# A change to a kernel

A Trainium2 kernel in raw Bass. Each change is traced through the code before it is run; then its result is given, and at the end why.

## The inputs

From the reference program:

~~~python
D_MODEL = 1024
BATCH = 1
SEQ = 1024
DEPTH = 1
DEC_BATCH = 8
DEC_SEQ = 8
PAST_LEN = 8192
PAGE_SIZE = 128
H_A = 4
DK_A = 128
DV_A = 256
W_A_QK = H_A * DK_A
W_A_V = H_A * DV_A
H_B = 8
DK_B = 128
DV_B = 128
W_B_QK = H_B * DK_B
W_B_V = H_B * DV_B
CONV_W = 4
C_CONV = 2 * W_B_QK + W_B_V
D_FF = 4 * D_MODEL
PLE_DIM = 256
MLSTM_CHUNK = 64
GDN_CHUNK = 64
EPS = 1e-6
F_BIAS_LO = 3.0
F_BIAS_HI = 6.0
IN_SIZES = (W_A_QK, W_A_QK, W_A_V, H_A, H_A, W_A_V, C_CONV, H_B, H_B, W_B_V, D_MODEL, D_MODEL)
N_IN = sum(IN_SIZES)
kernel_name = 'hybrid_mlstm_gdn_decode_step'
_drawn_inputs = setup_inputs
def setup_inputs(seed: int = 0) -> dict:
    key = jax.random.key(seed)
    ks = jax.random.split(key, 32)
    f32 = jnp.float32
    def nrm(k, shape, s):
        return (s * jax.random.normal(k, shape, dtype=f32)).astype(f32)
    dt = jnp.exp(jax.random.uniform(ks[16], (DEPTH, H_B), minval=math.log(1e-3), maxval=math.log(1e-1), dtype=f32))
    return {
        'x_prompt': nrm(ks[0], (BATCH, SEQ, D_MODEL), 1.0),
        'x_sample': nrm(ks[1], (DEC_BATCH, DEC_SEQ, D_MODEL), 1.0),
        'p_prompt': nrm(ks[2], (DEPTH, BATCH, SEQ, PLE_DIM), 1.0),
        'p_sample': nrm(ks[3], (DEPTH, DEC_BATCH, DEC_SEQ, PLE_DIM), 1.0),
        'state_mlstm_C': nrm(ks[4], (DEPTH, DEC_BATCH, H_A, DK_A, DV_A), 0.5),
        'state_mlstm_n': nrm(ks[5], (DEPTH, DEC_BATCH, H_A, DK_A), 0.5),
        'state_mlstm_m': 1.0 + nrm(ks[6], (DEPTH, DEC_BATCH, H_A), 0.5),
        'state_gdn_S': nrm(ks[7], (DEPTH, DEC_BATCH, H_B, DK_B, DV_B), 0.3),
        'state_gdn_conv': nrm(ks[8], (DEPTH, DEC_BATCH, CONV_W - 1, C_CONV), 1.0),
        'g_mix': 1.0 + nrm(ks[9], (DEPTH, D_MODEL), 0.05),
        'w_in': nrm(ks[10], (DEPTH, D_MODEL, N_IN), D_MODEL ** -0.5),
        'b_igate': nrm(ks[11], (DEPTH, H_A), 0.1),
        'b_fgate': jnp.linspace(F_BIAS_LO, F_BIAS_HI, H_A, dtype=f32)[None, :] + nrm(ks[12], (DEPTH, H_A), 0.1),
        'g_norm_a': 1.0 + nrm(ks[13], (DEPTH, W_A_V), 0.05),
        'conv_w': nrm(ks[14], (DEPTH, CONV_W, C_CONV), CONV_W ** -0.5),
        'a_log': jnp.log(jax.random.uniform(ks[15], (DEPTH, H_B), minval=1.0, maxval=16.0, dtype=f32)),
        'dt_bias': dt + jnp.log(-jnp.expm1(-dt)),
        'g_norm_b': 1.0 + nrm(ks[17], (DEPTH, DV_B), 0.05),
        'w_pa': nrm(ks[18], (DEPTH, W_A_V, D_MODEL), W_A_V ** -0.5),
        'w_pb': nrm(ks[19], (DEPTH, W_B_V, D_MODEL), W_B_V ** -0.5),
        'w_out': nrm(ks[20], (DEPTH, D_MODEL, D_MODEL), D_MODEL ** -0.5),
        'g_ffn': 1.0 + nrm(ks[21], (DEPTH, D_MODEL), 0.05),
        'w_up': nrm(ks[22], (DEPTH, D_MODEL, D_FF), D_MODEL ** -0.5),
        'w_down': nrm(ks[23], (DEPTH, D_FF, D_MODEL), D_FF ** -0.5),
        'g_ple': 1.0 + nrm(ks[24], (DEPTH, D_MODEL), 0.05),
        'w_pg': nrm(ks[25], (DEPTH, D_MODEL, D_MODEL), D_MODEL ** -0.5),
        'w_pp': nrm(ks[26], (DEPTH, PLE_DIM, D_MODEL), PLE_DIM ** -0.5),
        'g_final': 1.0 + nrm(ks[27], (D_MODEL,), 0.05),
    }
def setup_inputs(seed=0):
    import zlib
    import numpy as np
    out = dict(_drawn_inputs(seed))
    spreads = {}
    factors = {'g_norm_a': 3.872, 'g_norm_b': 3.759, 'g_ple': 30.338}
    for name, (base, spread) in spreads.items():
        noise = np.random.default_rng([zlib.crc32(name.encode()), seed]).standard_normal(out[name].shape)
        drawn = base * np.exp(spread * noise) if base else spread * noise
        out[name] = __import__('jax').numpy.asarray(drawn.astype(out[name].dtype))
    for name, factor in factors.items():
        out[name] = (out[name] * factor).astype(out[name].dtype)
    return out
~~~

## The kernel

This version passes the check below. Parts that the changes do not touch are left out, as marked.

~~~python
from contextlib import ExitStack
from math import log
import concourse.bass as bass
from concourse import mybir
F32 = mybir.dt.float32
F32R = mybir.dt.float32r
ALU = mybir.AluOpType
ACT = mybir.ActivationFunctionType
AX_X = mybir.AxisListType.X
P = 128
D = 1024
KT = D // P
SEQ = 1024
NB, NS = 8, 8
T = SEQ + NB * NS
L = 128
NC = SEQ // L
NCH = NC + 1
TP = NCH * L
GROUPS = [(0, 384), (384, 384), (768, T - 768)]
NG = len(GROUPS)
H_A, DK, DV_A = 4, 128, 256
H_B, DV_B = 8, 128
# ... lines 24 to 33 left out
O_Q, O_K, O_V = 0, 512, 1024
# ... lines 35 to 38 left out
class Event:
    def __init__(self, sem, per=1):
        self.sem, self.per = sem, per
# ... lines 42 to 46 left out
def wait(eng, ev, turn, n):
    eng.wait_ge(ev.sem, ev.at(turn, n))
class Chain:
    def __init__(self, eng, sem, per=0):
        self.eng, self.sem, self.per, self.turn, self.n = eng, sem, per, 0, 0
    def start(self, turn):
        self.turn, self.n = turn, 0
    def __call__(self, ins):
        self.n += 1
        ins.then_inc(self.sem, 1)
        self.eng.wait_ge(self.sem, self.turn * self.per + self.n)
    def end(self):
        assert self.n == self.per, (self.n, self.per)
class Banks:
    def __init__(self, tensors, slots, sem, name):
        self.tensors, self.slots = tensors, {s: i for i, s in enumerate(slots)}
        nb = len(tensors)
        self.uses = [len(range(b, len(slots), nb)) for b in range(nb)]
        self.full = [sem(f"{name}_full{b}") for b in range(nb)]
        self.took = [sem(f"{name}_taken{b}") for b in range(nb)]
# ... lines 67 to 83 left out
    def filled(self, ins, slot):
        ins.then_inc(self.full[self.slots[slot] % len(self.tensors)], 1)
    def read(self, eng, turn, slot):
        b, n = self._at(turn, slot)
        eng.wait_ge(self.full[b], n + 1)
        return self.tensors[b]
    def taken(self, eng, turn, slot):
        b, n = self._at(turn, slot)
        eng.wait_ge(self.took[b], n + 1)
    def release(self, ins, slot):
        ins.then_inc(self.took[self.slots[slot] % len(self.tensors)], 1)
# ... lines 95 to 103 left out
    return ap.unsqueeze(1).to_broadcast([ap.shape[0], n, ap.shape[1]])
# ... lines 105 to 142 stand in the diff
            for i, (a, b) in enumerate(passes):
# ... lines 144 to 158 left out
def build(nc, x_prompt, x_sample, p_prompt, p_sample, state_C, state_n, state_m, state_S, state_conv, g_mix, w_in,
# ... lines 160 to 172 left out
    def event(name, per=1):
        return Event(sem(name), per)
    def landed(name, per=1):
        return Landed(sem(name), per)
    def scratch(name, shape):
        return nc.dram_tensor(name, shape, F32, kind="Internal").ap()
    def sbuf_in(stack):
        return lambda name, shape, dt=F32: stack.enter_context(nc.sbuf_tensor(name, shape, dt))
# ... lines 181 to 186 left out
    win = w_in[0]
    with ctx:
        ctx.enter_context(nc.allow_non_contiguous_dma(reason="small vectors, loaded once"))
        keep = sbuf_in(ctx)
        psum = [ctx.enter_context(nc.psum_tensor(f"bank{b}", [P, 512], F32)) for b in range(8)]
# ... lines 192 to 211 left out
        with ExitStack() as alias:
# ... lines 213 to 218 stand in the diff
        def prologue():
            with ExitStack() as st:
                sb = sbuf_in(st)
# ... lines 222 to 225 left out
                ssq, rs = sb("ssq", [P, NCH]), sb("rs", [P, NCH])
# ... lines 227 to 244 left out
                def raw_copy(eng, half, c, copy):
                    w = rows(c)
                    eng.wait_ge(s_tr[half], c + 1)
# ... lines 248 to 251 left out
                with nc.Block() as block:
                    @block.sync
                    def _(sp):
# ... lines 255 to 262 left out
                        for o, n, q in GATES:
                            sp.dma_start(gwr[:, :, q:q + n], win[:, o:o + n].rearrange("(k p) n -> p k n", p=P)).then_inc(s_w, 16)
# ... lines 265 to 269 left out
                    def _(pool):
# ... lines 271 to 273 left out
                        pool.memset(lnq[:], -0.5 * log(DK)).then_inc(s_const, 1)
# ... lines 275 to 293 left out
                    def _(pe):
# ... lines 295 to 336 left out
                    def _(act):
# ... lines 338 to 383 left out
                    def _(dve):
# ... lines 385 to 428 left out
        def gates(sb):
# ... lines 430 to 451 left out
            s_y, s_i = sem("gate_y"), sem("gate_i_moved")
# ... lines 453 to 466 left out
            class gate:
# ... lines 468 to 476 left out
                def moves(sp):
                    sp.wait_ge(s_y, NG)
                    sp.dma_start(IR[RF:RF + H_A, :], Y[RI:RI + H_A, :]).then_inc(s_i, 16)
                def stores(sp):
                    sp.wait_ge(s_m, 5)
                    sp.dma_start(m_prompt.rearrange("a b h -> h (a b)"), MLAST[RF:RF + H_A, NC - 1:NC]).then_inc(s_rows, 16)
                    sp.dma_start(m_sample[0].rearrange("b h -> h b"), MLAST[RF:RF + H_A, NC:16]).then_inc(s_rows, 16)
# ... lines 484 to 488 left out
                    sp.dma_start(ROWS_A[:, 0, :], R[3][RF:RF + H_A, :]).then_inc(s_rows, 16)
                    sp.dma_start(ROWS_A[:, 1, :], R[3][RB:RB + H_A, :]).then_inc(s_rows, 16)
                    sp.dma_start(DECS_A, DEC[RF:RF + H_A, :]).then_inc(s_rows, 16)
# ... lines 492 to 513 left out
                def product(pe):
                    for g, (o, w) in enumerate(GROUPS):
                        if g == 2:
                            pe.wait_ge(s_y, 1)
                        for k in range(KT):
                            for i, (x, y) in enumerate(((GWL, hhi), (GWH, hlo), (GWH, hhi))):
# ... lines 520 to 527 stand in the diff
                    for c in range(NCH):
# ... lines 529 to 535 left out
                def softplus(act):
                    act.wait_ge(s_b, 64)
                    act.activation(coef[RA:RA + 32, :], coef[RA:RA + 32, :], ACT.Exp).then_inc(s_coef, 1)
                    act.wait_ge(s_y, NG)
                    act.activation(A[:], Y[:], ACT.Abs).then_inc(s_act, 1)
                    act.wait_ge(s_act, 1)
                    act.activation(A[:], A[:], ACT.Exp, scale=-1.0).then_inc(s_act, 1)
# ... lines 543 to 548 left out
                def cumulated(act):
# ... lines 550 to 552 left out
                    act.activation(R[2][RF:RF + 32, 0:T], M[RF:RF + 32, :], ACT.Exp, scale=-1.0).then_inc(s_exp, 1)
# ... lines 554 to 562 left out
                def columns(act):
                    for c in range(NCH):
                        act.wait_ge(s_t, c + 1)
                        src = psum[6 + c % 2][:, 0:3 * P].rearrange("p (i q r) -> p i q r", i=3, r=32)
                        act.activation(TT[:, c], src[:, :, 1:4, 0:8], ACT.Copy).then_inc(s_tc, 1)
                def preacts(dve):
                    dve.wait_ge(s_b, 64)
                    dve.wait_ge(s_c, 4)
                    for g, (o, w) in enumerate(GROUPS):
                        dve.wait_ge(s_p, g + 1)
                        dve.tensor_scalar(Y[:, o:o + w], psum[6 + g % 2][:, 0:w], bias[:], sign[:], ALU.add, ALU.mult).then_inc(s_y, 1)
                def cumulate(dve):
# ... lines 575 to 578 left out
                    dve.wait_ge(s_y, NG)
# ... lines 580 to 597 left out
                def exponents(dve):
# ... lines 599 to 617 left out
                    for part, lo, hi, n in ((prompt, 0, NC, L), (sample, NC, 16, NS)):
                        dve.tensor_tensor(part(R[1], RF), part(R[0], RF), over_tokens(CD[f, lo:hi], n), ALU.add).then_inc(s_e, 1)
# ... lines 620 to 627 left out
                def tables(dve):
# ... lines 629 to 634 left out
                    for v, i in ((0, 0), (1, 1), (2, 2)):
                        ins = dve.tensor_copy(GTA[:, :, v, :].rearrange("p h c -> p c h"), TT[:, :, i, RF // 32 - 1, 0:H_A])
                    ins.then_inc(s_done, 1)
                    dve.wait_ge(s_done, 1)
            return gate
# ... lines 640 to 646 stand in the diff
                return [("dense", j, g) for g in range(NG)]
            def normed(j):
                return [("n", j, g) for g in range(NG)]
            def thirds(*names):
                return [(n, t) for n in names for t in range(3)]
            def order(nxt):
                slots = thirds("p1") + dense(Q_) + [("rep", 0), ("rep", 1)] + dense(V_)[:2] + normed(Q_) + dense(V_)[2:]
                if nxt:
                    slots += dense(K_)[:1] + thirds("e0") + dense(K_)[1:] + dense(Z_)[:1] + thirds("kt", "p2")
                    slots += dense(Z_)[1:2] + thirds("vt") + dense(Z_)[2:]
                else:
                    slots += dense(Z_)[:1] + thirds("e0") + dense(Z_)[1:] + thirds("kt", "p2", "vt")
                for l in range(LOW, LEVELS):
# ... lines 660 to 666 stand in the diff
            early += [("rep", 0), ("rep", 1)] + dense(K_)[2:] + thirds("e0", "kt", "p2", "vt")
            early += order(True)[order(True).index(("z", LOW, 0)):]
            FB = Banks(psum[0:3], dense(K_), sem, "b_first")
            KB0 = Banks(psum[6:8], normed(K_), sem, "b_first_norm")
            ZB = Banks(psum[3:6] + psum[0:3], early, sem, "b_zero")
            B = Banks(psum[0:6], order(True), sem, "b_main")
            LB = Banks(psum[0:6], order(False), sem, "b_last")
            SB = Banks(psum[6:8], scan, sem, "b_scan")
# ... lines 675 to 678 left out
            def read(eng, h, slot):
                banks, turn = ring(h)
                return banks.read(eng, turn, slot)
            def taken(eng, h, slot):
                banks, turn = ring(h)
                banks.taken(eng, turn, slot)
            def release(ins, h, slot):
# ... lines 686 to 695 stand in the diff
                off = sb("b_off", [P, P])
# ... lines 697 to 699 left out
                with ExitStack() as gst:
                    gate = gates(sbuf_in(gst))
# ... lines 702 to 742 left out
                onorm, oscaled = event("b_o_norms", 2), event("b_o_scaled")
# ... lines 744 to 751 left out
                with nc.Block() as block:
                    @block.sync
                    def _(sp):
                        def slab(h, j, pos, head):
                            WS.load(sp, h, pos, win[:, bass.ds(head * P + OFFS[j], P)])
                        def row(h, i):
                            sp.dma_start((GAM, EG, KB)[i][:], ROWS_B[i, bass.ds(h, 1), :].to_broadcast([P, TP])).then_inc(s_row[i].sem, 16)
# ... lines 759 to 765 left out
                            sp.dma_start(S_sample[0, :, bass.ds(h, 1)].rearrange("b a k v -> k (b a) v"), SS[:]).then_inc(s_st.sem, 16)
# ... lines 767 to 772 stand in the diff
                                wait(sp, dx, h, 3)
                                row(h + 1, 0)
# ... lines 775 to 777 left out
                            else:
                                slab(h, Z_, 3, h)
                            if scan:
# ... lines 781 to 786 stand in the diff
                                wait(sp, qd, h, 1)
                                wait(sp, gl, h, 1)
                                row(h + 1, 1)
                            if scan:
                                store_out(h - 1)
                                wait(sp, s_st, h - 1, 2)
# ... lines 793 to 798 stand in the diff
                        slab(0, Q_, 1, 0)
                        gate.moves(sp)
                        slab(0, V_, 2, 0)
                        slab(0, Z_, 3, 0)
# ... lines 803 to 815 stand in the diff
                        row(1, 1)
                        slab(1, V_, 2, 1)
# ... lines 818 to 826 left out
                    def _(pool):
# ... lines 828 to 833 stand in the diff
                            pool.memset(SM[:, l - LOW, :], 0.0).then_inc(s_mask, 1)
# ... lines 835 to 861 left out
                        def turn(h, scan, nxt):
                            if scan:
                                unit_lower(h)
                                WS.split_lo(pool, h, 3)
                            if nxt:
                                WS.split_lo(pool, h, 4)
                            wait(pool, kn, h, 2)
                            wait(pool, s_row[1], h, 1)
                            if scan:
                                SB.taken(pool, h - 1, ("o", NC))
                            pool.tensor_tensor(QD[:], QN[:], EG[:], ALU.mult).then_inc(qd.sem, 1)
# ... lines 873 to 878 stand in the diff
                        pool.memset(QDM[:], 0.0).then_inc(s_zero, 1)
# ... lines 880 to 885 left out
                    def _(pe):
                        def claim(h, slot, *needs):
                            banks, turn = ring(h)
# ... lines 889 to 903 left out
                        def whole(h, j, g, wh, pos):
                            for _ in group(h, j, g, wh, pos):
                                pass
                        def woven(h, j, g, wh, pos, steps):
                            for _ in group(h, j, g, wh, pos, (3, 6)):
                                next(steps, None)
                            next(steps, None)
# ... lines 911 to 915 left out
                        def scan_steps(h):
# ... lines 917 to 991 left out
                        def turn(h, scan, nxt):
                            steps = scan_steps(h - 1) if scan else iter(())
# ... lines 994 to 1071 left out
                        for t in range(3):
                            taken(pe, 0, ("wk", t))
                        with pe.Fori(1, H_B - 1) as h:
                            turn(h, True, True)
# ... lines 1076 to 1083 stand in the diff
                        def seq(x):
                            return x[:, HALO + SEQ:XP_LEN].rearrange("p (b t) -> p b t", t=SP_LEN)
                        def halo(h, j):
# ... lines 1087 to 1091 left out
                            act.activation(seq(XPB)[:, :, 0:HALO], TAPS[:, TAP[j], 0:24].rearrange("p (b t) -> p b t", t=HALO),
                                           ACT.Copy).then_inc(halos.sem, 1)
                        def copy_out(r, j, g):
                            a, w = GROUPS[g]
                            src = read(act, r, ("dense", j, g))
                            n = min(w, SEQ - a)
                            ins = act.activation(XPB[:, HALO + a:HALO + a + n], src[:, 0:n], ACT.Copy)
                            if n < w:
                                ins = act.activation(seq(XPB)[:, :, HALO:], src[:, n:w].rearrange("p (b t) -> p b t", t=NS), ACT.Copy)
                            release(ins, r, ("dense", j, g))
                        def first_tap(r, h, j):
# ... lines 1103 to 1108 left out
                            act.activation(CV[:, 0:CV_LEN], XPB[:, 0:CV_LEN], ACT.Copy, scale=TAPS[:, TAP[j], 24:25]).then_inc(tap0.sem, 1)
# ... lines 1110 to 1123 left out
                        def exps(r, j):
                            for g in range(NG):
                                taken(act, r, ("n", j, g))
                            act.activation(SQ[:, 0:T], SQ[:, 0:T], ACT.Exp, scale=-0.5, bias=(zero, lnq)[j][:]).then_inc(rn.sem, 1)
# ... lines 1128 to 1131 left out
                        def u_copy(h, c):
                            src = SB.read(act, h, ("u", c))
                            SB.release(act.activation(U[c % 2][:], src[:, 0:P], ACT.Copy), ("u", c))
                        def o_copy(h, c):
                            src = SB.read(act, h, ("o", c))
                            SB.release(act.activation(O[:, c * L:c * L + L], src[:, 0:P], ACT.Copy), ("o", c))
# ... lines 1138 to 1252 left out
                        def first_turn():
# ... lines 1254 to 1297 left out
                            squares(1, K_, KN)
                            levels(0, True)
                        first_turn()
# ... lines 1301 to 1312 stand in the diff
                            dve.tensor_copy(TAPS[:].unsqueeze(2), CT[:, :, bass.ds(h, 1), :]).then_inc(taps.sem, 1)
# ... lines 1314 to 1333 left out
                        def scaled_k(h):
                            wait(dve, kn, h, 1)
                            wait(dve, s_row[2], h, 1)
                            dve.tensor_tensor(KB[:], KN[:], KB[:], ALU.mult).then_inc(kb.sem, 1)
# ... lines 1338 to 1362 left out
                        def out_sums(h):
                            SB.taken(dve, h, ("o", NC))
                            dve.tensor_tensor(SQO[:], O[:], O[:], ALU.mult).then_inc(osum.sem, 1)
                            wait(dve, osum, h, 1)
                            dve.tensor_reduce(ssum[:], chunks(SQO[:]), AX_X, ALU.add).then_inc(osum.sem, 1)
# ... lines 1368 to 1441 left out
                        def split(h, pos, r, j):
                            banks, turn = ring(r)
                            WS.split_hi(dve, h, pos, banks, after=(turn, ("dense", j, NG - 1)))
                        def turn(h, scan, nxt):
# ... lines 1446 to 1464 left out
                            if scan:
                                state(h - 1, 6)
# ... lines 1467 to 1474 stand in the diff
                                conv(h, V_, i)
# ... lines 1476 to 1480 left out
                            last_states(h)
# ... lines 1482 to 1489 stand in the diff
                                for i in range(1, W):
# ... lines 1491 to 1518 left out
                        gate.cumulate(dve)
                        for i in range(1, W):
# ... lines 1521 to 1530 stand in the diff
                        scaled_k(0)
                        split(0, 4, 0, V_)
# ... lines 1533 to 1551 left out
                            turn(h, True, True)
# ... lines 1553 to 1561 stand in the diff
            E1 = DV_A + 1
# ... lines 1563 to 1583 stand in the diff
            def taken(eng, h, slot):
                banks, turn = ring(h)
                banks.taken(eng, turn, slot)
            def release(ins, h, slot):
# ... lines 1588 to 1595 stand in the diff
                ST = sb("a_st", [P, TP])
                KW = sb("a_kw", [P, TP])
# ... lines 1598 to 1627 left out
                with nc.Block() as block:
                    @block.sync
                    def _(sp):
                        def slab(h, j):
                            e = 8 if j == 1 else 1
                            o = offset(h, j) if e == 1 else h * (P // e) + O_Q // e
                            WS.load(sp, h, j, win.rearrange("k (x e) -> k x e", e=e)[:, bass.ds(o, P // e), :])
                        def row(h, i):
                            src = ROWS_A[bass.ds(h, 1), i]
                            sp.dma_start((ROW, WIN)[i][:], src.to_broadcast([P, TP])).then_inc(s_row[i].sem, 16)
                        def store_out(h):
                            for i, n in enumerate(("ta", "tb")):
# ... lines 1640 to 1647 stand in the diff
                                wait(sp, dx, h, 3)
                                row(h + 1, 0)
                                slab(h + 1, K_)
                                wait(sp, qi, h, 1)
                                row(h + 1, 1)
# ... lines 1653 to 1666 stand in the diff
                        turn(H_A - 1, True, False)
                        store_out(H_A - 1)
                        wait(sp, s_ha, H_A - 1, 2)
# ... lines 1670 to 1689 stand in the diff
                    @block.tensor
                    def _(pe):
                        def claim(h, slot, *needs):
                            banks, turn = ring(h)
# ... lines 1694 to 1708 left out
                        def whole(r, h, j, g):
                            for _ in group(r, h, j, g):
                                pass
                        def woven(r, h, j, g, steps):
                            for _ in group(r, h, j, g, (3, 6)):
                                next(steps, None)
                            next(steps, None)
# ... lines 1716 to 1731 left out
                        def scan_steps(h):
# ... lines 1733 to 1761 left out
                        def outputs(h, t):
                            if t == 0:
                                wait(pe, hsc, h, 1)
                            for n, e in (("ta", 0), ("tb", P)):
                                bank = SB.claim(pe, h, (n, t))
                                for i in range(3):
# ... lines 1768 to 1776 stand in the diff
                            for g in range(NG):
                                whole(h, h, OA_, g)
                                if g == 0:
                                    for n in range(NG):
                                        taken(pe, h, ("dense", VB_, n))
                                matrices(h, g)
                            steps = scan_steps(h)
                            for g in range(NG):
                                woven(h, h, OB_, g, steps)
                            if nxt:
                                for g in range(NG):
                                    woven(h, h + 1, K_, g, steps)
                                for g in range(NG):
                                    whole(h, h + 1, Q_, g)
# ... lines 1791 to 1803 stand in the diff
                            taken(pe, H_A - 2, ("dense", Q_, g))
                        turn(H_A - 1, True, False)
                        for t in range(3):
                            outputs(H_A - 1, t)
                    @block.scalar
                    def _(act):
                        def copy_out(r, j, g):
                            a, w = GROUPS[g]
                            src = read(act, r, ("dense", j, g))[:, 0:w]
                            if j < OA_:
                                ins = act.activation((K, Q, V0, V1)[j][:, a:a + w], src, ACT.Copy, scale=DK ** -0.5 if j == Q_ else 1.0)
                            else:
                                ins = act.activation(OG[j - OA_][:, a:a + w], src, ACT.Tanh, scale=0.5)
                            release(ins, r, ("dense", j, g))
# ... lines 1818 to 1836 left out
                        def row_norms(h):
                            wait(act, fin, h, NL)
                            act.activation(rr[:], rr[:], ACT.Ln).then_inc(lnr.sem, 1)
                            wait(act, lnr, h, 1)
# ... lines 1841 to 1848 stand in the diff
                                wait(act, s_st, h - 1, 4)
# ... lines 1850 to 1863 left out
                            if nxt:
                                for g in range(NG):
                                    copy_out(h, K_, g)
                                for g in range(2):
                                    copy_out(h, Q_, g)
                            row_norms(h)
                            if nxt:
# ... lines 1871 to 1879 stand in the diff
                        turn(H_A - 1, True, False)
                    @block.vector
                    def _(dve):
# ... lines 1883 to 1904 left out
                        def queries(h):
                            wait(dve, s_row[1], h, 1)
                            dve.tensor_tensor(Q[:], Q[:], WIN[:], ALU.mult).then_inc(qi.sem, 1)
                            wait(dve, qi, h, 1)
                            dve.tensor_copy(QM[:].rearrange("p (b x) -> p b x", x=P + NS)[:, :, 0:NS], sequences(Q)).then_inc(qm.sem, 1)
# ... lines 1910 to 1959 left out
                        def split(h, j, r, last):
# ... lines 1961 to 1974 stand in the diff
                            queries(h)
                            if nxt:
                                split(h + 1, K_, h, OA_)
# ... lines 1978 to 1983 left out
                            if nxt:
                                split(h + 1, VA_, h, K_)
# ... lines 1986 to 1994 stand in the diff
                        with dve.Fori(1, H_A - 1) as h:
                            turn(h, True, True)
                        turn(H_A - 1, True, False)
                        for t in range(3):
                            out_gate(H_A - 1, t)
        def tail():
            NBLK, HALF = F_FF // D, KT // 2
            S_A, S_B = 0, KT
# ... lines 2003 to 2008 left out
            B = Banks(psum[0:6], dense, sem, "t_main")
# ... lines 2010 to 2013 left out
            with ExitStack() as st:
                sb = sbuf_in(st)
                WS = Weights(sb, sem, "t_w", per=2)
# ... lines 2017 to 2064 left out
                s_y = landed("t_y_stored", NCH)
                with nc.Block() as block:
                    @block.sync
                    def _(sp):
# ... lines 2069 to 2134 left out
                    def _(pool):
# ... lines 2136 to 2185 left out
                    def _(pe):
# ... lines 2187 to 2193 left out
                        def slab(s, j, hi, lo, kt=KT):
                            for g in range(NG):
                                group(s, j, g, hi, lo, kt)
# ... lines 2197 to 2201 left out
                        def slab_by_tile(s, j, hi, lo, need):
                            WS.ready(pe, s, j)
                            slots = [("dense", j, g) for g in range(NG)]
# ... lines 2205 to 2416 left out
                                B.release(dve.tensor_tensor(x, x, G2[:, a:a + w], ALU.add), ("dense", 0, g))
# ... lines 2418 to 2431 left out
                                B.release(dve.tensor_tensor(x, x, G2[:, a:a + w], ALU.add), ("dense", 1, g))
# ... lines 2433 to 2526 left out
                                B.release(dve.tensor_tensor(V2[:, a:a + w], src[:, 0:w], GR[:, a:a + w], ALU.mult), ("dense", j, g))
# ... lines 2528 to 2594 left out
~~~

## The check

Each version is built for the chip and then run in the instruction-level simulator with its race detector on. The run must end, and the outputs must be finite and agree with the reference within bounds. A version can fail by a data race, a semaphore race, a deadlock, NaN or inf, wrong values, a read of memory that it has not written, or a refusal by the build. The simulator fills memory that was never written with NaN and refuses most reads of bytes that still belong to an earlier tile. The race detector takes semaphore waits and drains, with what follows from them, as order. Queue order serves between TensorE's matmuls and transposes, except in the row-tile case below; on another engine it does not order a compute instruction's write after an earlier compute instruction's read, whatever the distance. It also counts as data races, when nothing orders them, two engines on one PSUM bank and 32-partition quadrant, reads included; two matmuls from different row tiles of one tiling mode into one bank and quadrant; and two Pool instructions in which different Q7 cores both read or both write the same 16 partitions, the cores being counted from each operand's start partition. A wait on an engine's compute instruction covers its earlier compute instructions. Most reads of SBUF or PSUM bytes last written under another tensor's name are refused, padding included.

## Change 1, to the kernel above

~~~diff
--- before.py
+++ after.py
@@ -105,38 +105,44 @@
 def slab_of(w, m, first=0, step=1):
     return w.rearrange("k (m s n) -> k m s n", s=step, n=P)[:, bass.ds(m, 1), first, :]
 class Weights:
-    def __init__(self, sb, sem, name, per, raw_slots=1):
-        self.per = per
+    def __init__(self, sb, sem, name, per, raw_slots=1, skip=0, split=None):
+        self.per, self.skip = per, skip
         self.rs = raw_slots
         self.raw = [sb(f"{name}_raw{s}", [P, KT, P], F32) for s in range(raw_slots)]
-        self.hi = [sb(f"{name}_hi{s}", [P, KT, P], F32R) for s in range(2)]
-        self.lo = [sb(f"{name}_lo{s}", [P, KT, P], F32R) for s in range(2)]
+        if split is None:
+            split = [[sb(f"{name}_{n}{s}", [P, KT, P], F32R) for s in range(2)] for n in ("hi", "lo")]
+        self.hi, self.lo = split
         self.landed = [sem(f"{name}_landed{s}") for s in range(raw_slots)]
         self.hi_done, self.lo_done = sem(f"{name}_hi_done"), sem(f"{name}_lo_done")
+    def count(self, h, j):
+        return h * self.per + j - self.skip
     def load(self, eng, h, j, src, kt=KT):
-        n = h * self.per + j
+        n = self.count(h, j)
         if not (isinstance(n, int) and n < self.rs):
             eng.wait_ge(self.lo_done, n - self.rs + 1)
         pattern = "(k p) a n -> p k (a n)" if len(src.shape) == 3 else "(k p) n -> p k n"
         eng.dma_start(self.raw[j % self.rs][:, 0:kt, :], src.rearrange(pattern, p=P)).then_inc(
             self.landed[j % self.rs], 16)
     def split_hi(self, dve, h, j, banks, kt=KT, after=None):
-        n = h * self.per + j
-        dve.wait_ge(self.landed[j % self.rs], (h * (self.per // self.rs) + j // self.rs + 1) * 16)
+        n = self.count(h, j)
+        dve.wait_ge(self.landed[j % self.rs], (h * (self.per // self.rs) + (j - self.skip) // self.rs + 1) * 16)
         if after is not None:
-            banks.read(dve, *after)
+            if after:
+                banks.read(dve, *after)
         elif j >= 2:
             banks.read(dve, h, ("dense", j - 2, NG - 1))
         elif not (isinstance(n, int) and n < 2):
             banks.read(dve, h - 1, ("dense", j - 2 + self.per, NG - 1))
         dve.tensor_copy(self.hi[j % 2][:, 0:kt, :], self.raw[j % self.rs][:, 0:kt, :]).then_inc(self.hi_done, 1)
     def split_lo(self, pool, h, j, kt=KT):
-        n = h * self.per + j
+        n = self.count(h, j)
         pool.wait_ge(self.hi_done, n + 1)
         pool.tensor_tensor(self.lo[j % 2][:, 0:kt, :], self.raw[j % self.rs][:, 0:kt, :],
                            self.hi[j % 2][:, 0:kt, :], ALU.subtract).then_inc(self.lo_done, 1)
     def ready(self, pe, h, j):
-        pe.wait_ge(self.lo_done, h * self.per + j + 1)
+        n = self.count(h, j) + 1
+        if not isinstance(n, int) or n > 0:
+            pe.wait_ge(self.lo_done, n)
     def product(self, pe, j, out, hi, lo, kt=KT, start=True, stop=True, first=0):
         passes = [(self.lo[j % 2], hi), (self.hi[j % 2], lo), (self.hi[j % 2], hi)]
         for k in range(first, kt):
@@ -213,6 +219,11 @@
             gwbuf = sbuf_in(alias)
             GWH = gwbuf("gw_hi", [P, KT, P], F32R)
             GWL = gwbuf("gw_lo", [P, KT, P], F32R)
+        CARRIED = 3 * TP + 4 * KT * P
+        with ExitStack() as alias:
+            cbuf = sbuf_in(alias)
+            CK, CQ, CV0 = (cbuf(n, [P, TP]) for n in ("c_k", "c_q", "c_v0"))
+            CW = [[cbuf(f"c_{n}{s}", [P, KT, P], F32R) for s in range(2)] for n in ("hi", "lo")]
         RI, RF, RA, RB = 0, 32, 64, 96
         GATES = ((O_I, H_A, RI), (O_F, H_A, RF), (O_A, H_B, RA), (O_BETA, H_B, RB))
         ROOTS = [[(P, slice(0, 3))], [(P, slice(3, 6))], [(P, slice(6, NC)), (NB * NS, slice(NC, NCH))]]
@@ -520,8 +531,8 @@
                                 ins = pe.matmul(psum[6 + g % 2][:, 0:w], x[:, k, :], y[:, k, o:o + w],
                                                 start=(k == 0 and i == 0), stop=(k == KT - 1 and i == 2))
                         ins.then_inc(s_p, 1)
-                def taken(pe):
-                    pe.wait_ge(s_y, NG)
+                def taken(eng):
+                    eng.wait_ge(s_y, NG)
                 def turned(pe):
                     pe.wait_ge(s_exp, 9)
                     pe.wait_ge(s_e, 8)
@@ -640,7 +651,8 @@
         def delta():
             OFFS = (O_QKV + H_B * DK, O_QKV, O_QKV + 2 * H_B * DK, O_Z)
             TAP = (1, 0, 2)
-            K_, Q_, V_, Z_ = range(4)
+            K_, Q_, V_, Z_, AK_, AQ_, AV_ = range(7)
+            NEXT = {AK_: (H_B - 1, 4), AQ_: (H_B, 1), AV_: (H_B, 2)}
             S8, NB8 = 8, P // 8
             LOW = 3
             def dense(j):
@@ -660,7 +672,7 @@
                     slots += [("z", l, t) for t in range(3)] + [("e", l, t) for t in range(3)]
                     slots += [("d", l, t) for t in range(3)] if l < LEVELS - 1 else []
                     slots += normed(K_) if nxt and l == LOW else []
-                return slots + thirds("wk")
+                return slots + thirds("wk") + ([] if nxt else dense(AK_) + dense(AQ_) + dense(AV_))
             scan = [(n, c) for c in range(NCH) for n in (("u", "s", "o") if c < NC else ("u", "o", "s0", "s1"))] + \
                    [("turn", t) for t in range(3)]
             early = dense(Q_) + dense(V_) + dense(Z_)[:2] + normed(Q_) + thirds("p1") + dense(Z_)[2:] + dense(K_)[:2]
@@ -686,10 +698,11 @@
                 ring(h)[0].release(ins, slot)
             with ExitStack() as st:
                 sb = sbuf_in(st)
+                sb("b_carried", [P, CARRIED])
+                KN, QN, VS = CK, CQ, CV0
+                WS = Weights(sb, sem, "b_w", per=4, split=CW)
                 XPB = sb("b_xp", [P, XP_LEN])
                 CV = sb("b_cv", [P, XP_LEN])
-                WS = Weights(sb, sem, "b_w", per=4)
-                KN, QN, VS = (sb(n, [P, TP]) for n in ("b_k", "b_q", "b_v"))
                 TAPS = sb("b_taps", [P, 3, 28])
                 HG = sb("b_hg", [P, 4, NCH])
                 SM = sb("b_sm", [P, LEVELS - LOW, P])
@@ -767,6 +780,9 @@
                         def store_out(h):
                             SB.taken(sp, h, ("turn", 2))
                             sp.dma_start(HB[bass.ds(h, 1)].rearrange("a p t -> p (a t)"), HBT[:, 0:T]).then_inc(s_hb.sem, 16)
+                        def ahead(j):
+                            o = {AK_: O_K, AQ_: O_Q, AV_: O_V}[j]
+                            WS.load(sp, *NEXT[j], win[:, o:o + P])
                         def turn(h, scan, nxt):
                             if nxt:
                                 slab(h, K_, 3, h + 1)
@@ -781,6 +797,8 @@
                                 store_state(h - 1)
                             if nxt:
                                 slab(h + 1, Q_, 1, h + 1)
+                            else:
+                                ahead(AK_)
                             if scan:
                                 store_samples(h - 1)
                             if nxt:
@@ -793,6 +811,10 @@
                                 samples(h)
                             if nxt:
                                 slab(h + 1, V_, 2, h + 1)
+                            else:
+                                ahead(AQ_)
+                                ahead(AV_)
+                                WS.load(sp, H_B, 3, win[:, O_V + P:O_V + 2 * P])
                         slab(0, K_, 0, 0)
                         gate.loads(sp)
                         sp.dma_start(gb[:], g_norm_b.rearrange("a n -> n a")).then_inc(s_gb, 16)
@@ -803,13 +825,13 @@
                         gate.stores(sp)
                         for i in (0, 2, 1):
                             row(0, i)
+                        slab(0, K_, 4, 1)
                         sp.wait_ge(gate.done, 1)
                         samples(0)
                         wait(sp, dx, 0, 3)
                         row(1, 0)
                         read(sp, 0, ("p1", 2))
                         row(1, 2)
-                        slab(0, K_, 4, 1)
                         slab(1, Q_, 1, 1)
                         wait(sp, qd, 0, 1)
                         wait(sp, gl, 0, 1)
@@ -828,6 +850,7 @@
                         gate.zeros(pool)
                         WS.split_lo(pool, 0, 0)
                         WS.split_lo(pool, 0, 1)
+                        gate.taken(pool)
                         for x in (KN, QN, VS):
                             pool.memset(x[:, T:TP], 0.0).then_inc(s_mask, 1)
                         for l in range(LOW, LEVELS):
@@ -873,6 +896,9 @@
                             if nxt:
                                 WS.split_lo(pool, h + 1, 1)
                                 WS.split_lo(pool, h + 1, 2)
+                            else:
+                                for n in ((h, 4), (h + 1, 1), (h + 1, 2), (h + 1, 3)):
+                                    WS.split_lo(pool, *n)
                         WS.split_lo(pool, 0, 3)
                         pool.wait_ge(gate.done, 1)
                         pool.memset(WKM[:], 0.0).then_inc(s_zero, 1)
@@ -1076,8 +1102,15 @@
                         for t in range(3):
                             taken(pe, H_B - 2, ("wk", t))
                         turn(H_B - 1, True, False)
-                        for _ in scan_steps(H_B - 1):
+                        steps = scan_steps(H_B - 1)
+                        for j in (AK_, AQ_):
+                            for g in range(NG):
+                                woven(H_B - 1, j, g, *NEXT[j], steps)
+                        whole(H_B - 1, AV_, 0, *NEXT[AV_])
+                        for _ in steps:
                             pass
+                        for g in range(1, NG):
+                            whole(H_B - 1, AV_, g, *NEXT[AV_])
                         scan_turn(H_B - 1)
                     @block.scalar
                     def _(act):
@@ -1301,12 +1334,23 @@
                         with act.Fori(1, H_B - 1) as h:
                             turn(h, True, True)
                         turn(H_B - 1, True, False)
-                        for c in range(NCH):
-                            u_copy(H_B - 1, c)
-                            o_copy(H_B - 1, c)
+                        def ahead(j, g):
+                            a, w = GROUPS[g]
+                            src = read(act, H_B - 1, ("dense", j, g))
+                            ins = act.activation((KN, QN, VS)[j - AK_][:, a:a + w], src[:, 0:w], ACT.Copy,
+                                                 scale=DK ** -0.5 if j == AQ_ else 1.0)
+                            release(ins, H_B - 1, ("dense", j, g))
+                        for n in range(2 * NCH):
+                            (u_copy, o_copy)[n % 2](H_B - 1, n // 2)
+                            if n % 3 == 2:
+                                ahead(AK_ + n // 9, n // 3 % 3)
                         out_logs(H_B - 1)
+                        wait(act, onorm, H_B - 1, 1)
                         out_exps(H_B - 1)
+                        ahead(AV_, 0)
                         out_scale(H_B - 1)
+                        for g in range(1, NG):
+                            ahead(AV_, g)
                     @block.vector
                     def _(dve):
                         def new_taps(h):
@@ -1467,8 +1511,7 @@
                                 state(h - 1, 7)
                                 sample_update(h - 1)
                             expand(h)
-                            if nxt:
-                                split(h, 4, h, V_)
+                            split(h, 4, h, V_)
                             if scan:
                                 out_sums(h - 1)
                             for i in range(1, W):
@@ -1482,8 +1525,7 @@
                             unit(h, Q_, QN)
                             if scan:
                                 out_gate(h - 1)
-                            if nxt:
-                                split(h + 1, 1, h, K_)
+                            split(h + 1, 1, h, K_ if nxt else Z_)
                             keys(h, scan)
                             scores(h)
                             if nxt:
@@ -1521,10 +1563,10 @@
                             conv(0, K_, i)
                         split(0, 2, -1, K_)
                         gate.exponents(dve)
+                        split(0, 3, 0, Q_)
                         unit(0, K_, KN)
                         for i in range(1, W):
                             conv(0, Q_, i)
-                        split(0, 3, 0, Q_)
                         dve.wait_ge(s_mask, MASKS)
                         gate.tables(dve)
                         exponents(0)
@@ -1553,9 +1595,12 @@
                         turn(H_B - 1, True, False)
                         for c in range(NC):
                             state(H_B - 1, c)
+                            if c == 4:
+                                split(H_B, 2, H_B - 1, AK_)
                         sample_update(H_B - 1)
+                        out_sums(H_B - 1)
                         sample_state(H_B - 1)
-                        out_sums(H_B - 1)
+                        split(H_B, 3, H_B - 1, AQ_)
                         out_gate(H_B - 1)
         def mlstm():
             NJ = 6
@@ -1563,21 +1608,21 @@
             K_, Q_, VA_, VB_, OA_, OB_ = range(NJ)
             def dense(j):
                 return [("dense", j, g) for g in range(NG)]
-            def order(nxt):
-                slots = dense(VA_) + dense(VB_)
+            def order(nxt, first=False):
+                slots = ([] if first else dense(VA_)) + dense(VB_)
                 for t in range(3):
                     slots += [("dense", OA_, t)] + [(n, t) for n in ("kt", "va", "vb", "p")]
                 return slots + dense(OB_) + (dense(K_) + dense(Q_) if nxt else [])
             scan = [(n, c) for c in range(NC) for n in ("c", "num")] + [("num", NC)] + [("cs", b) for b in range(NB)]
             turn_ = [(n, t) for t in range(3) for n in ("ta", "tb")]
-            FB = Banks(psum[0:6], dense(K_) + dense(Q_), sem, "a_first")
+            ZB = Banks(psum[0:6], order(True, first=True), sem, "a_zero")
             B = Banks(psum[0:6], order(True), sem, "a_main")
             LB = Banks(psum[0:6], order(False), sem, "a_last")
             SB = Banks(psum[6:8], scan + turn_, sem, "a_scan")
             def ring(h):
-                if isinstance(h, int) and h in (-1, H_A - 1):
-                    return (FB if h < 0 else LB), 0
-                return B, h
+                if isinstance(h, int) and h in (0, H_A - 1):
+                    return (LB if h else ZB), 0
+                return B, h - 1
             def read(eng, h, slot):
                 banks, turn = ring(h)
                 return banks.read(eng, turn, slot)
@@ -1588,8 +1633,10 @@
                 ring(h)[0].release(ins, slot)
             with ExitStack() as st:
                 sb = sbuf_in(st)
-                WS = Weights(sb, sem, "a_w", per=NJ, raw_slots=2)
-                K, Q, V0, V1 = (sb(n, [P, TP]) for n in ("a_k", "a_q", "a_v0", "a_v1"))
+                sb("a_carried", [P, CARRIED])
+                K, Q, V0 = CK, CQ, CV0
+                WS = Weights(sb, sem, "a_w", per=NJ, raw_slots=2, skip=VB_ + 1, split=CW)
+                V1 = sb("a_v1", [P, TP])
                 OG = [sb(f"a_o{i}", [P, T]) for i in range(2)]
                 ROW, WIN = sb("a_row", [P, TP]), sb("a_win", [P, TP])
                 DECS, DALL = sb("a_dec", [P, 16]), sb("a_decs", [P, H_A * 16])
@@ -1640,8 +1687,8 @@
                                 SB.taken(sp, h, (n, 2))
                                 sp.dma_start(HA[bass.ds(h, 1), i].rearrange("a p t -> p (a t)"), HT[i][:, 0:T]).then_inc(s_ha.sem, 16)
                         def turn(h, later, nxt):
-                            slab(h, OA_)
                             if later:
+                                slab(h, OA_)
                                 store_out(h - 1)
                             slab(h, OB_)
                             if nxt:
@@ -1653,14 +1700,11 @@
                                 slab(h + 1, Q_)
                                 slab(h + 1, VA_)
                                 slab(h + 1, VB_)
-                        slab(0, K_)
+                        slab(0, OA_)
+                        row(0, 0)
                         sp.dma_start(ga[:], g_norm_a[0].rearrange("(m p) -> p m", p=P)).then_inc(s_ga, 16)
-                        slab(0, Q_)
-                        for i in range(2):
-                            row(0, i)
+                        row(0, 1)
                         sp.dma_start(DALL[:], DECS_A.rearrange("h c -> (h c)").unsqueeze(0).to_broadcast([P, H_A * 16])).then_inc(s_dec, 16)
-                        slab(0, VA_)
-                        slab(0, VB_)
                         turn(0, False, True)
                         with sp.Fori(1, H_A - 1) as h:
                             turn(h, True, True)
@@ -1670,20 +1714,17 @@
                         wait(sp, s_st, H_A - 1, 4)
                     @block.gpsimd
                     def _(pool):
-                        WS.split_lo(pool, 0, K_)
                         for x in (K, Q, V0, V1):
                             pool.memset(x[:, T:TP], 0.0).then_inc(s_init, 1)
                         pool.memset(QM[:], 0.0).then_inc(s_init, 1)
                         pool.memset(VT[:, :, DV_A:E1], 1.0).then_inc(s_init, 1)
-                        def turn(h, nxt):
-                            for j in (VB_, OA_, OB_):
+                        def turn(h, nxt, later=True):
+                            for j in (VB_, OA_, OB_) if later else (OA_, OB_):
                                 WS.split_lo(pool, h, j)
                             if nxt:
                                 for j in (K_, Q_, VA_):
                                     WS.split_lo(pool, h + 1, j)
-                        WS.split_lo(pool, 0, Q_)
-                        WS.split_lo(pool, 0, VA_)
-                        turn(0, True)
+                        turn(0, True, False)
                         with pool.Fori(1, H_A - 1) as h:
                             turn(h, True)
                         turn(H_A - 1, False)
@@ -1768,9 +1809,9 @@
                                     ins = pe.transpose(bank[:, i * L:i * L + L], NUM[:, 3 * t + i, e:e + P], ident[:])
                                 SB.filled(ins, (n, t))
                         def turn(h, later, nxt):
-                            for g in range(NG):
-                                whole(h, h, VA_, g)
-                                if later:
+                            if later:
+                                for g in range(NG):
+                                    whole(h, h, VA_, g)
                                     outputs(h - 1, g)
                             for g in range(NG):
                                 whole(h, h, VB_, g)
@@ -1791,13 +1832,10 @@
                             else:
                                 for _ in steps:
                                     pass
-                        for j in (K_, Q_):
-                            for g in range(NG):
-                                whole(-1, 0, j, g)
                         pe.wait_ge(s_init, 6)
+                        turn(0, False, True)
                         for g in range(NG):
-                            taken(pe, -1, ("dense", Q_, g))
-                        turn(0, False, True)
+                            taken(pe, 0, ("dense", Q_, g))
                         with pe.Fori(1, H_A - 1) as h:
                             turn(h, True, True)
                         for g in range(NG):
@@ -1841,8 +1879,9 @@
                             act.activation(rr[:], rr[:], ACT.Exp, scale=-0.5).then_inc(lnr.sem, 1)
                         def turn(h, later, nxt):
                             weights(h)
-                            for g in range(NG):
-                                copy_out(h, VA_, g)
+                            if later:
+                                for g in range(NG):
+                                    copy_out(h, VA_, g)
                             for g in range(NG):
                                 copy_out(h, VB_, g)
                             if later:
@@ -1871,9 +1910,6 @@
                                 copy_out(h, Q_, 2)
                             store_states(h)
                         states(0)
-                        for j in (K_, Q_):
-                            for g in range(NG):
-                                copy_out(-1, j, g)
                         turn(0, False, True)
                         with act.Fori(1, H_A - 1) as h:
                             turn(h, True, True)
@@ -1961,14 +1997,17 @@
                             banks, turn = ring(r)
                             WS.split_hi(dve, h, j, banks, after=(turn, ("dense", last, NG - 1)))
                         def turn(h, later, nxt):
-                            split(h, VB_, h - 1, Q_)
                             if later:
+                                split(h, VB_, h - 1, Q_)
                                 wait(dve, og, h - 1, 1)
                             exponents(h)
                             if later:
                                 for t in range(3):
                                     out_gate(h - 1, t)
-                            split(h, OA_, h, VA_)
+                            if later:
+                                split(h, OA_, h, VA_)
+                            else:
+                                WS.split_hi(dve, h, OA_, None, after=())
                             split(h, OB_, h, VB_)
                             for t in range(3):
                                 matrices(h, t)
@@ -1986,9 +2025,6 @@
                             row_sums(h)
                             gates(h)
                             scaled(h)
-                        WS.split_hi(dve, 0, K_, FB)
-                        WS.split_hi(dve, 0, Q_, FB)
-                        split(0, VA_, -1, K_)
                         dve.wait_ge(s_ga, 16)
                         dve.wait_ge(s_dec, 16)
                         turn(0, False, True)
~~~

### Trace

1. Hunks in order.
- `Weights`: `skip`, `split`, `count`; `ready` drops waits ≤ 0; `after=()` means no wait.
- Aliases `c_k`, `c_q`, `c_v0` and `c_hi/lo` at the stack base.
- `gate.taken(eng)`.
- delta: jobs `AK_`, `AQ_`, `AV_`, `NEXT`, nine more `LB` slots; KN, QN, VS and the weight halves move to the aliases.
- SP: `ahead`, a (H_B, 3) load, `slab(0, K_, 4, 1)` moved up.
- Pool: `gate.taken`, four more splits.
- PE: woven AK, AQ, then AV. ACT: `ahead` copies. DVE: extra splits, reordered tail.
- mlstm: FB becomes ZB, `ring` shifted by one, `skip=4`, head 0's K, Q, VA and VB work removed, `taken` moved.

2. Space and names. The carried block is 3·1152 + 4·1024 floats = 7552·4 = 30208 bytes, equal to the three tiles and four halves it replaces. Both phases allocate it first in their stack. K, Q and V0 are written and read under `c_*` names in both, so the name rule holds.

3. Does the base overlap GWH/GWL? Those take bytes 0 to 8192, over CK (0–4608) and CQ (4608–9216). The memset of KN[:, 1088:1152] covers 4352–4608, inside `gw_lo`. The new `gate.taken(pool)` waits `s_y` ≥ 3, after DVE's wait on all gate products. DVE's later KN work stands behind `gate.cumulate`, with `dve.wait_ge(s_y, NG)`. That is ordered.

4. delta counters. AK is n = 7·4+4 = 32, AQ 33, AV 34, the VB slab 35. Their halves alternate 0, 1, 0, 1. Landed waits are 33, 34, 35 and 36 times 16. Each load waits `lo_done` ≥ n with one raw slot. DVE splits in the order 32, 33, 34, 35 and Pool follows it. The split guards V_, Z_, AK_, AQ_ name the last users of slots 0, 1, 0, 1.

5. Deadlock in the last delta turn? DVE's `split(h + 1, 1, h, Z_)` needs the AQ load, which needs Pool's split of AK at the end of Pool's turn. Before it Pool needs `kn` 2 and `("o", NC)` of h-1. DVE's `unit(h, Q_, QN)` and `out_sums(h - 1)` come earlier than that split. SP's `store_out(h - 1)` needs `out_gate(h - 1)`, also earlier. `sample_state(h - 1)`'s place is left out, so nothing is concluded from it.

6. ACT's interleave: n = 2, 5, 8 take AK 0–2 and n = 11, 14, 17 take AQ 0–2. PE fills in that order. AV 0 reuses AK 0's bank (six slots later), released after n = 2. The KN write follows AK's fill, which PE issues after its `kt` and `p2` reads; PE order plus the wait on `full` covers them. QN is read by Pool for QD, which precedes the Pool splits that AQ's `ready` waits for. The internal steps of the scan are left out.

7. First delta turn. `split(0, 3, 0, Q_)` now precedes `unit(0, K_, KN)`; it needs Z landed and Q's products, and Q leads `early`. SP's moved load waits `lo_done` ≥ 4, Pool's split of Z, which stands before Pool's `gate.done` wait. No cycle appears in the printed lines.

8. mlstm weight counters. OA at head 0 is n = 0, OB 1, K of head 1 n = 2. Landed: K of head 1 gives 3 + (-4)//2 + 1 = 2, Q 3 + (-3)//2 + 1 = 2, VB 3 + (-1)//2 + 1 = 3. These agree with raw slots 0, 1, 1. `ready(0, VB_)` gives n = 0 and no wait; its halves in slot 1 came from delta. `s_init` still receives 4+1+1 = 6.

9. mlstm rings. The new rule is `if isinstance(h, int) and h in (0, H_A - 1)` → ZB or LB, else `return B, h - 1`. Inside `dve.Fori(1, H_A - 1)`, h is a runtime value. `turn(h, True, True)` begins with `split(h, VB_, h - 1, Q_)`. Its third argument is a loop expression, not an int, so even at h = 1 it selects B with turn h-2 = -1 rather than ZB. What does it wait for?

10. `order(True)` has 3+3+15+3+3+3 = 30 slots, five per bank. `("dense", Q_, 2)` is index 29: bank 5, fifth use, n = 4 within a turn. With turn -1 the wait in `read` is -5 + 4 + 1 = 0, which `full[5]` meets at the start. The real fill went to ZB: 27 slots, index 26, bank 2, on another semaphore. Formerly `ring` gave B and turn 0 here, hence a wait for 5. At h = 2 the new wait is turn 0 and is real. So the first loop trip alone has lost its guard.

11. What does that guard protect? VB_ is j = 3, half slot 1; Q_ is j = 1, also slot 1. PE's turn 0 ends with `whole(h, h + 1, Q_, g)`, g = 0..2, reading `hi[1]` and `lo[1]`. DVE's `tensor_copy(self.hi[j % 2]...)` for VB of head 1 overwrites `hi[1]`, and Pool's split then overwrites `lo[1]`.

12. Does another wait order it? The landed wait does not: the VB load (n = 5) asks only `lo_done` ≥ 4, the Q split itself, not Q's matmuls. `split(1, VA_, 0, K_)` asks K g = 2, before Q on PE. ACT's turn copies Q 0 and 1, then runs `row_norms(h)`, and only then `copy_out(h, Q_, 2)`; so a DVE wait on `lnr` reaches at most Q g = 1. `wait(dve, og, h - 1, 1)` stands after the split.

13. The moved `taken(pe, 0, ("dense", Q_, g))` before the loop makes PE wait for ACT's reads of ZB. It orders PE's later claims on B, but not DVE's write. The bodies of `row_sums`, `gates` and `scaled` are left out; head 0's scan steps run on PE before `whole` of Q, so their results give no reason to follow Q g = 2.

14. Other ring uses with h-1 in the loop: PE's `outputs(h - 1, g)`, DVE's `out_gate(h - 1, t)` and SP's `store_out(h - 1)` go through SB, which `ring` does not serve. For `turn(H_A - 1, ...)` the argument is the int 2, giving B with turn 1, which is right.

15. Weighing. The delta part holds in the printed lines. The first mlstm loop trip has a zero wait where DVE needs PE's last reads of Q's weights for head 1. DVE's write to `c_hi1` and PE's Q g = 2 reads should be reported as unordered, with Pool's `c_lo1` write behind them. Wrong values would follow only on an unlucky schedule; the race is expected first.

Verdict before the run: it fails with a data race (chance of passing: 8 in 100).

### Result

The version failed with a data race.

~~~text
RaceCondition: Single-core race (core 0)
WRITE(c_hi1) without proper synchronization with prior op READ(c_hi1) which is PE instruction #4938, but this WRITE is only synchronized with PE instructions through #4935.
Prior Instruction I-5997 :  PE Matmult out=[dt.float32@bank2_set:[[512, 128], [1, 320]]] in=[dt.float32r@hhi_set+768:[[8704, 128], [1, 320]], dt.float32r@c_hi1_set:[[1024, 128], [1, 128]]] start_tensor_calc=False stop_tensor_calc=False tile_size=(128, 128) tile_position=(0, 0) 
Current Instruction I-7679 : DVE TensorCopy wait:S[a_main_full5]>=R[DVE_tmp_7676] out=[dt.float32r@c_hi1_set:[[1024, 128], [1, 1024]]] in=[dt.float32@a_w_raw1_set:[[1024, 128], [1, 1024]]]  update:S[a_w_hi_done]++1
~~~

## Trying a fix

Steps 9 to 12 found it: `a_main_full5` is step 10's empty wait, and the `c_hi1` write is VB's split at head 1. PE #4938 writes `bank2`, 320 columns: Q's group 2 in ZB. DVE's cover ends at #4935. DVE needs ZB's fill before its loop.

~~~diff
--- before.py
+++ after.py
@@ -2029,4 +2029,5 @@
                         dve.wait_ge(s_dec, 16)
                         turn(0, False, True)
+                        read(dve, 0, ("dense", Q_, NG - 1))
                         with dve.Fori(1, H_A - 1) as h:
                             turn(h, True, True)
~~~

The added `read` waits for ZB's bank 2 to be filled five times, so every head-0 read of Q's halves precedes the split; Pool's write to `c_lo1` follows through `hi_done`. PE reaches that fill without needing DVE's head-1 work, so no cycle is visible. The last head already waits on B turn 1. The remaining risk is a second fault in left-out lines, such as another use of the shifted ring. Chance of passing: 85 in 100.

The patched version passed the check.

The pass confirms that the added `read` closes the reported race and that the shifted ring leaves no other fault that the check sees; the patched version was not run on a chip. The patch cures: VB's split opens DVE's next turn anyway, so no overlap and no part of the change is given up. Inside the loop the first trip's own threshold stays 0, now behind the real wait. The printed lines show no other place to mend.

## Why change 1 failed

The rule is the message's: a write must be synchronized with the prior read of the same bytes. Before the change the same call chose B at turn 0 and waited for 5, a count of real fills. A chip is exposed too: the Trainium skill's architecture page says engines synchronize only through semaphores and that unsynced concurrent access to the same memory is a real hazard. No chip run shows damage.

The trace in hindsight. The verdict was right, and steps 9 to 12 decided it. One summary is too broad: step 1 says head 0's VB work was removed, but only the load and the splits of its weights went; PE's VB products and ACT's copies of them stay. Step 13's "head 0's scan steps run on PE before `whole` of Q" rests on the left-out body of `scan_steps`, and steps 5 and 6 also lean on left-out lines. The patched version leaves the delta changes as they were, so the points that steps 5 to 7 left open are closed for the simulator. The write to `c_lo1` named in step 15 was not reported; it waits on the `hi` split, which is now ordered.

To carry over. When a first turn gets its own semaphore ring and the main ring's turn shifts by one, evaluate every call with `h - 1` inside the runtime loop at its first trip: an int test does not catch a loop expression, and a threshold of 0 guards nothing.
